# A change to a kernel

A Trainium2 kernel in raw Bass for eight cores. Each change is traced through the code before it is run; then its result is given, and at the end why.

## The inputs

From the reference program:

~~~python
D_MODEL = 1024
BATCH = 4
SEQ = 8192
DEPTH = 1
CHUNK = 64
MIX_WIDTH = D_MODEL
CONV_WIDTH = MIX_WIDTH // 2
CONV_GROUPS = 8
CONV_K = 3
GMLP_WIDTH = MIX_WIDTH - CONV_WIDTH
GMLP_HEADS = 8
GMLP_HEAD_DIM = GMLP_WIDTH // GMLP_HEADS
GMLP_BLOCK = 128
D_FF = 4 * D_MODEL
IN_PROJ = 3 * CONV_WIDTH + 2 * GMLP_WIDTH
EPS = 1e-6
kernel_name = "hybrid_conv_gmlp_parallel_block"
def setup_inputs(seed: int = 0) -> dict:
    key = jax.random.key(seed)
    ks = jax.random.split(key, 16)
    f32 = jnp.float32
    nrm = lambda k, shape, scale: (jax.random.normal(k, shape, f32) * scale)
    return {
        "x": jax.random.normal(ks[0], (BATCH, SEQ, D_MODEL), f32),
        "norm1_g": 1.0 + nrm(ks[1], (DEPTH, D_MODEL), 0.02),
        "w_in": nrm(ks[2], (DEPTH, D_MODEL, IN_PROJ), D_MODEL ** -0.5),
        "conv_w": nrm(ks[3], (DEPTH, CONV_WIDTH, CONV_K), CONV_K ** -0.5),
        "gmlp_ln_g": 1.0 + nrm(ks[4], (DEPTH, GMLP_WIDTH), 0.02),
        "gmlp_ln_b": nrm(ks[5], (DEPTH, GMLP_WIDTH), 0.02),
        "gmlp_ws": nrm(ks[6], (DEPTH, GMLP_HEADS, GMLP_BLOCK, GMLP_BLOCK), GMLP_BLOCK ** -0.5),
        "gmlp_bs": 1.0 + nrm(ks[7], (DEPTH, GMLP_HEADS, GMLP_BLOCK), 0.02),
        "out_norm_conv_g": 1.0 + nrm(ks[8], (DEPTH, CONV_WIDTH), 0.02),
        "out_norm_gmlp_g": 1.0 + nrm(ks[9], (DEPTH, GMLP_WIDTH), 0.02),
        "w_out": nrm(ks[10], (DEPTH, MIX_WIDTH, D_MODEL), MIX_WIDTH ** -0.5),
        "norm2_g": 1.0 + nrm(ks[11], (DEPTH, D_MODEL), 0.02),
        "w_up": nrm(ks[12], (DEPTH, D_MODEL, D_FF), D_MODEL ** -0.5),
        "w_down": nrm(ks[13], (DEPTH, D_FF, D_MODEL), D_FF ** -0.5),
        "final_g": 1.0 + nrm(ks[14], (D_MODEL,), 0.02),
    }
~~~

## The kernel

This version passes the check below. Parts that the changes do not touch are left out, as marked.

~~~python
import contextlib
import random
import numpy as np
import concourse.bass as bass
import concourse.mybir as mybir
from concourse.bass_utils import run_bass_kernel_spmd
F32 = mybir.dt.float32
BF16 = mybir.dt.bfloat16
F16 = mybir.dt.float16
ALU = mybir.AluOpType
AF = mybir.ActivationFunctionType
NCORES = 8
D = 1024
SEQ = 8192
BATCH = 4
TOK = SEQ * BATCH // NCORES
MT = 512
NMT = TOK // MT
NGRP = NMT // 2
EPS = 1e-6
NPRM = 52
HW = 32
KB = 1024
PG = 512
TH = 256
ENGS = ("pe", "act", "dve", "pool", "sp")
DMA_FIRST, DMA_LAT = 2.3, {"sp": 2.0, "act": 2.0, "pool": 3.5}
class Op:
    __slots__ = ("eng", "fn", "dma_key", "deps", "needs_inc", "sem", "semval", "waits", "idx", "occ", "dur",
                 "nbytes", "preds", "succs", "npred", "ready_t", "start", "finish", "key", "banks", "opens", "late",
                 "margin", "packet",
                 "fixed")
class Bank:
    def __init__(self, log):
        self.ops, self.left, self.phys = [], 0, None
        self.full, self.seeded = True, False
        log.append(self)
    def __getitem__(self, ix):
        return Late(self, lambda t: t[ix])
    def keys(self):
        return [("ps", id(self))]
class Late:
    def __init__(self, bank, fn):
        self.bank, self.fn = bank, fn
    def rearrange(self, *a, **k):
        return Late(self.bank, lambda t: self.fn(t).rearrange(*a, **k))
    def ap(self):
        return self.fn(self.bank.phys)
def real(x):
    return x.ap() if isinstance(x, Late) else x
class Queues:
    def __init__(self, rate=310e3):
        self.rate, self.t, self.work = rate, DMA_FIRST, {"sp": [], "pool": []}
    def drain(self, work, until):
        t, end = self.t, {"sp": self.t, "pool": self.t}
        a, b = work["sp"], work["pool"]
        while (a or b) and t < until:
            heads = [q[0] for q in (a, b) if q]
            total = sum(h[1] for h in heads)
            step = min(min(h[0] / h[1] for h in heads) * total / self.rate, until - t)
            t += step
            for n, q in (("sp", a), ("pool", b)):
                if q:
                    q[0][0] -= step * self.rate * q[0][1] / total
# ... lines 65 to 68 left out
    def issue(self, eng, t, nbytes, weight):
        if t > self.t:
            self.drain(self.work, t)
            self.t = t
        self.work[eng].append([float(nbytes), weight])
        return self.drain({q: [list(x) for x in w] for q, w in self.work.items()}, 1e9)[eng] + DMA_LAT[eng]
class Sched:
    def __init__(self):
        self.ops = []
        self.last_w = {}
        self.readers = {}
    def add(self, eng, fn, reads=(), writes=(), occ=0.1, dur=None, dma_key=None, nbytes=0, key=None, banks=(), margin=0.0,
            packet=1.0):
        op = Op()
        op.margin, op.packet = margin, packet
        op.eng, op.fn, op.dma_key, op.idx, op.nbytes = eng, fn, dma_key, len(self.ops), nbytes
        op.occ = occ
        op.dur = occ + 0.09 if dur is None else dur
        op.key, op.fixed = op.idx if key is None else key, key is not None
        op.banks = banks
        op.opens = None
        for b in banks:
            if not b.ops:
                op.opens = b
            b.ops.append(op)
            b.left += 1
        op.deps, op.needs_inc, op.sem, op.semval, op.waits = [], False, None, None, []
# ... lines 96 to 106 left out
        for k in reads:
            self.readers.setdefault(k, []).append(op)
        for k in writes:
            self.last_w[k] = op
            self.readers[k] = []
        deps.pop(id(op), None)
        op.deps = list(deps.values())
        self.ops.append(op)
        return op
    def schedule(self, phys, rounds=8, tries=120):
# ... lines 117 to 121 left out
        for t in range(tries + 1):
            if t:
                for o, k in best[5].items():
                    o.key = k if o.fixed else k + rnd.gauss(0, 0.3)
            for _ in range(3 if t else rounds + 1):
                for op, deps in base:
                    op.deps = deps
                    for b in op.banks:
                        b.left = len(b.ops)
                keys = {op: op.key for op, _ in base}
                order = self.place([op for op, _ in base], phys)
                if len(order) < len(base):
                    break
                est = max(o.finish for o in order)
                times = {o: (o.start, o.finish) for o in order}
                goal = sum(self.replay(order, d) for d in draws) / len(draws)
                if best is None or goal < best[0]:
                    best = (goal, order, [(o, o.deps) for o in order],
# ... lines 140 to 186 left out
        def dur(o):
            return o.dur if o.dma_key is None else o.occ + o.nbytes / dma_rate + DMA_LAT[o.eng] + 2 * o.margin
# ... lines 189 to 212 left out
    def place(self, ops, phys, lat=0.12):
# ... lines 214 to 231 left out
        while True:
            best = None
            for e in ENGS:
# ... lines 235 to 239 left out
                def ready_at(o):
                    if o.opens is None:
                        return o.ready_t
                    if len(free) <= reserve and o.idx > unopened[max(0, min(len(free), len(unopened)) - 1)]:
                        return 1e9
                    return max(o.ready_t, soon_full if o.opens.seeded else soon)
                horizon = max(t_free[e], min(ready_at(o) for o in lst))
                if horizon >= 1e9:
# ... lines 248 to 270 left out
            if op.dma_key is not None:
                op.finish = queues.issue(op.eng, st + op.occ, op.nbytes, op.packet) + op.margin
            else:
                op.finish = st + op.dur - op.occ + occ
            order.append(op)
            for b in op.banks:
                b.left -= 1
                if b.left == 0:
                    last = [o for o in b.ops if o.eng != "pe"] + [o for o in b.ops if o.eng == "pe"][-1:]
                    free.append([b.phys, max(o.finish for o in b.ops) + lat, last, b.full])
            for sc in op.succs:
                sc.npred -= 1
                sc.ready_t = max(sc.ready_t, op.finish + lat)
                if sc.npred == 0:
                    ready[sc.eng].append(sc)
        return order
    def resolve(self):
        keys = []
        for op in self.ops:
            op.waits = [d for d in op.deps if not (d.eng == "pe" and op.eng == "pe")]
            for d in op.waits:
                d.needs_inc = True
            if op.dma_key is not None:
                op.needs_inc = True
                if op.dma_key not in keys:
                    keys.append(op.dma_key)
        return keys
    def assign(self, eng_sems, dma_sems):
        cnt = {e: 0 for e in ENGS}
        dcnt = {}
        for op in self.ops:
            if op.dma_key is not None:
                dcnt[op.dma_key] = dcnt.get(op.dma_key, 0) + 16
                op.sem, op.semval = dma_sems[op.dma_key], dcnt[op.dma_key]
            elif op.needs_inc:
                cnt[op.eng] += 1
                op.sem, op.semval = eng_sems[op.eng], cnt[op.eng]
        self.final_dma = dict(dcnt)
# ... lines 309 to 325 left out
                ins.then_inc(op.sem, 1)
class Arena:
    def __init__(self, nc, base):
        self.nc, self.base = nc, base
    def buf(self, name, off, shape, dt):
        esz = 4 if dt == F32 else 2
        n = int(np.prod(shape))
        t = self.nc.alloc_sbuf_tensor_at(name, [128] + list(shape), dt, offset=self.base + off)
        return Buf(t, off, n * esz // (shape[0] if len(shape) > 1 else 1))
class Buf:
    def __init__(self, t, off, stride):
        self.t, self.off, self.stride = t, off, stride
    def __getitem__(self, ix):
        return self.t[ix]
    def keys(self, i=0, n=1):
        a = self.off + i * self.stride
        b = self.off + (i + n) * self.stride
        return [("sb", p) for p in range(a // PG, (b + PG - 1) // PG)]
    def cols(self, i, n, lo, hi):
        return [("sb", p) for j in range(i, i + n) for p in
                range((self.off + j * self.stride + lo) // PG, (self.off + j * self.stride + hi + PG - 1) // PG)]
def build_program():
    nc = bass.Bass("TRN2", target_bir_lowering=False)
    S = Sched()
    def din(name, shape):
        return nc.dram_tensor(name, shape, F32, kind="ExternalInput").ap()
    xT = din("xT", [NMT, 128, 8 * MT])
    xq = din("xq", [NMT, 128, 4, 4 * TH])
    xh = din("xh", [128, 8, HW])
    prm_d = din("prm", [128, NPRM])
    bsf_d = din("bsf", [128, 4, 128])
    wst_d = din("wst", [128, 8, 128])
    win_d = din("win", [5, 2, 128, 2048])
    wo_d = din("wo", [2, 128, 4 * 1024])
    wup_d = din("wup", [16, 128, 2048])
    wdn_d = din("wdn", [16, 128, 2048])
    oT = nc.dram_tensor("oT", [NMT, 128, 8 * MT], F32, kind="ExternalOutput").ap()
    x1_d = nc.dram_tensor("x1_s", [NMT, 128, 8 * MT], F32, kind="Internal").ap()
    es = contextlib.ExitStack()
    with es:
        base = (nc.sbuf_base + 1023) // 1024 * 1024
        ar = Arena(nc, base)
        PS = [es.enter_context(nc.psum_tensor(f"PS{i}", [128, MT], F32)) for i in range(8)]
        PRM = ar.buf("PRM", 0, [NPRM], F32)
        ONESD = ar.buf("ONESD", 256, [128], BF16)
        ONESE = ar.buf("ONESE", 512, [128], BF16)
        ONE1 = ar.buf("ONE1", 768, [64], F16)
        SMALL = ar.buf("SMALL", 1 * KB, [64], F32)
        IDN = ar.buf("IDN", 1280, [2, 128], F16)
        BIAS = ar.buf("BIAS", 2 * KB, [4, 128], F32)
        WST = ar.buf("WST", 4 * KB, [8, 128], F16)
        BIASK = BIAS.keys(0, 4)
        EPST = SMALL[:, 0:1]
        LNS, LNR, WMEAN, MSV = SMALL[:, 4:8], SMALL[:, 8:12], SMALL[:, 16:24], SMALL[:, 24:28]
        EPS2T = SMALL[:, 1:2]
        o = 6
        WV, WC, WX, WU, WB = [ar.buf(f"WIN{i}", (o + 14 * i) * KB, [7, 4, TH], F16) for i in range(5)]
        WIN = [WV, WU, WC, WX, WB]
        HD = ar.buf("HD", (o + 70) * KB, [4, 4, TH], F16)
        HR = [ar.buf("HR0", (o + 152) * KB, [4, 4, TH], F16), ar.buf("HR1", (o + 78) * KB, [4, 4, TH], F16)]
        WO = ar.buf("WO", (o + 86) * KB, [7, 4, MT], F16)
        YN = ar.buf("YN", (o + 114) * KB, [7, 4, TH], F16)
        Z = ar.buf("Z", (o + 128) * KB, [4, 640], F32)
        YA = ar.buf("YA", (o + 138) * KB, [4, MT], F32)
        VH = ar.buf("VH", (o + 146) * KB, [4, MT], F16)
        RSX = ar.buf("RSX", (o + 150) * KB, [MT], F32)
        V = ar.buf("V", (o + 160) * KB, [4, MT], F32)
        XQ = ar.buf("XQ", (o + 160) * KB, [4, 4, TH], BF16)
        YB = ar.buf("YB", (o + 168) * KB, [4, MT], F32)
        OB = [ar.buf(f"OB{i}", (o + 176 + 8 * i) * KB, [4, MT], F32) for i in range(2)]
        T = ar.buf("T", (o + 192) * KB, [4, TH], F32)
        DUMP = [ar.buf(f"DUMP{i}", (o + 192 + i) * KB, [MT], BF16) for i in range(2)]
        SQ = ar.buf("SQ", (o + 192) * KB, [4, MT], BF16)
        RSY = ar.buf("RSY", (o + 196) * KB, [MT], F32)
        MSB = [ar.buf(f"MSB{i}", (o + 198 + i) * KB, [MT], BF16) for i in range(2)]
        H2 = ar.buf("H2", o * KB, [7, 4, MT], F16)
        RING = [ar.buf(f"RING{i}", (o + 28 + 7 * i) * KB, [7, 4, 128], F16) for i in range(6)]
        A2 = ar.buf("A2", (o + 70) * KB, [8, 7, MT], BF16)
        SN = [ar.buf(f"SN{i}", (o + 132 + 6 * i) * KB, [3, MT], F32) for i in range(3)]
        SN4 = ar.buf("SN4", (o + 150) * KB, [MT], F32)
        RS2 = [ar.buf(f"RS2{i}", (o + 126 + 2 * i) * KB, [MT], F32) for i in range(3)]
        XS = [ar.buf(f"XS{i}", (o + 152 + 4 * i) * KB, [2, MT], F32) for i in range(2)]
        FSQ = [ar.buf(f"FSQ{i}", (o + a) * KB, [2, MT], BF16) for i, a in enumerate((160, 162, 152, 154))]
        RSL = [ar.buf(f"RSL{i}", (o + 164 + 2 * i) * KB, [MT], F32) for i in range(2)]
        EM = [ar.buf(f"EM{i}", (2 + i) * KB, [MT], BF16) for i in range(4)]
        R = [ar.buf("RA", (o + 168) * KB, [8, MT], F32), ar.buf("RB", (o + 184) * KB, [8, MT], F32)]
        assert base + (o + 200) * KB <= nc.sbuf_top
        XH = YB[:, 0, 0:8 * HW].rearrange("p (k j) -> p k j", k=8)
        RSH = YB[:, 1, 0:HW]
        CH = YB[:, 2, 0:4 * HW].rearrange("p (c j) -> p c j", c=4)
        ZH = YB[:, 3, 0:4 * HW].rearrange("p (c j) -> p c j", c=4)
        HQ = [ar.buf("HQ0", (o + 138) * KB, [8, HW], BF16), ar.buf("HQ1", (o + 139) * KB, [8, HW], F16)]
        SQH, HH = HQ[0][:, :, :], HQ[1][:, :, :]
        WSB = [ar.buf(f"WSB{i}", (o + 176 + 2 * i) * KB, [MT], F32) for i in range(3)]
        BSF = WSB[2][:, :].rearrange("p (c i) -> p c i", c=4)
        WSF = [WSB[i][:, :].rearrange("p (h i) -> p h i", h=4) for i in range(2)]
        G1, G2, GF, GCONV, GGM, GLN, BLN, CW = 0, 8, 16, 24, 28, 32, 36, 40
        CONST, ONES = [("const",)], [("const0",)]
        def pcol(b, k):
            return PRM[:, b + k:b + k + 1]
        rot = {}
        def nxt(name, n):
            v = rot.get(name, 0)
            rot[name] = (v + 1) % n
            return v
        banks = []
        def bank8(full=True):
            b = Bank(banks)
            b.full = full
            return b
        def pe(bank, mms, reads):
            def fn(e):
                ins = None
                for (o_, l, r, st, sp) in mms:
                    ins = e.matmul(real(o_), lhsT=l, rhs=r, start=st, stop=sp, skip_group_check=True)
                return ins
            occ = sum(max(r.shape[-1], 64) for (_o, _l, r, _s, _p) in mms) / 2370.0
            S.add("pe", fn, reads=reads, writes=bank.keys(), occ=occ, dur=occ + 0.2, banks=[bank])
        def act(out, in_, func, reads, writes, n=MT, **kw):
            aps = sum(1 for v in kw.values() if not isinstance(v, (int, float)))
            S.add("act", lambda e: e.activation(out=real(out), in_=real(in_), func=func, **kw), reads=reads,
                  writes=writes, occ=(n / 1.2 + 100 + 70 * aps) / 1000, dur=(n / 1.2 + 290 + 70 * aps) / 1000,
                  banks=[v.bank for v in (in_, out) if isinstance(v, Late)])
        def fork(src, dst):
            dst.seeded = True
            act(dst[:, :], src[:, :], AF.Identity, src.keys(), dst.keys())
        def dve(fn, reads, writes, n=MT, rate=1, src=None):
            S.add("dve", fn, reads=reads, writes=writes, occ=(n / rate + 90) / 960,
                  dur=(n / rate + 237) / 960, banks=[src.bank] if isinstance(src, Late) else [])
        def tt(out, in0, in1, op, reads, writes, n=MT, rate=1):
            dve(lambda e: e.tensor_tensor(out=out, in0=real(in0), in1=in1, op=op), reads, writes, n, rate, in0)
        def stt(out, in0, scalar, in1, op0, op1, reads, writes, n=MT):
            dve(lambda e: e.scalar_tensor_tensor(out=out, in0=real(in0), scalar=scalar, in1=in1, op0=op0, op1=op1),
                reads, writes, n + 53, 1, in0)
        def scale(ap, col, keys, n):
            dve(lambda e: e.tensor_scalar(out=ap, in0=ap, scalar1=col, scalar2=None, op0=ALU.mult), keys + CONST,
                keys, n, 4)
        def dma(eng, out, in_, reads, writes, dkey, nbytes, key=None, margin=0.5, packet=1.0, **kw):
            S.add(eng, lambda e: e.dma_start(out=out, in_=in_, **kw), reads=reads, writes=writes, dma_key=dkey,
                  nbytes=nbytes, occ=0.6 if eng == "sp" else 1.0, key=key, margin=margin, packet=packet)
        def rstd(out_ap, bank, n, writes, power=-0.5, eps=EPST):
            act(out_ap, bank[:, 0:n], AF.Ln, bank.keys() + ONES, writes, n=n, bias=eps, scale=1.0)
            act(out_ap, out_ap, AF.Exp, writes, writes, n=n, scale=power)
        def halve(q, n):
            h = n // 2
            tt(q[:, 0:h, :], q[:, 0:h, :], q[:, h:n, :], ALU.add, q.keys(0, n), q.keys(0, h), n=h * MT, rate=2)
        def stats(src, q, ones, extra):
            bank = bank8()
            for j in (0, 2):
                act(q[:, j:j + 2, :], src[:, j:j + 2, :], AF.Square, src.keys(j, 2), q.keys(j, 2), n=2 * MT)
            halve(q, 4)
            pe(bank, [(bank[:, :], ones[:, :], v, j == 0, j == 2) for j, v in enumerate((q[:, 0, :], q[:, 1, :], extra[:, :]))],
               q.keys(0, 2) + extra.keys() + ONES)
            return bank
        def first(n=[-1000]):
            n[0] += 1
            return n[0]
        def load_x(m, chain=None, n=2):
            for j in range(0, 4, n):
                after = [] if chain is None else chain[-3]
                landed = [("landed", "x", m, j)]
                dma("pool", HR[m % 2][:, j:j + n, :, :], xq[m, :, j:j + n, :].rearrange("p q (k t) -> p q k t", k=4),
                    after, HR[m % 2].keys(j, n) + landed, ("xl", m % 2, j), 4 * 128 * 1024 * n,
                    key=first() if m < 2 else None, margin=0.5 if m < 2 else 2.0, packet=1.7)
                if chain is not None:
                    chain.append(landed)
        QUAD = ((3, 2), (4, 1))
        def h_sums(m):
            v = HR[m % 2]
            tt(HD[:, 0:2, :, :], v[:, 0:2, :, :], v[:, 1:3, :, :], ALU.subtract, v.keys(0, 3), HD.keys(0, 2), n=8 * TH,
               rate=2)
            tt(HD[:, 2, :, :], HD[:, 1, :, :], v[:, 0, :, :], ALU.subtract, HD.keys(1) + v.keys(0), HD.keys(2), n=4 * TH,
               rate=2)
            tt(HD[:, 3, :, :], v[:, 3, :, :], HD[:, 2, :, :], ALU.add, HD.keys(2) + v.keys(3), HD.keys(3), n=4 * TH,
               rate=2)
        def form(m, b):
            h, i = (HD, (0, 2, 5, 6).index(b)) if b in (0, 2, 5, 6) else (HR[m % 2], b - 1)
            return h[:, i, :, :], h.keys(i)
# ... lines 504 to 518 left out
        def halo():
            act(SQH, XH, AF.Square, YB.keys(0), HQ[0].keys(), n=256)
            bank = bank8(False)
            pe(bank, [(bank[:, 0:HW], ONESD[:, :], SQH[:, k, :], k == 0, k == 7) for k in range(8)],
               HQ[0].keys() + ONES)
            rstd(RSH, bank, HW, YB.keys(1))
            tt(HH, XH, RSH.unsqueeze(1).broadcast_to([128, 8, HW]), ALU.mult, YB.keys(0, 2), HQ[1].keys(), n=8 * HW)
        WQ = ((0, 3), (1, 2))
        def halo_part(w, read):
            bank = bank8(False)
            pe(bank, [(bank[:, HW * c:HW * (c + 1)], w[:, WQ[k // 4][c // 2], k % 4, 128 * (c % 2):128 * (c % 2) + 128],
                       HH[:, k, :], k == 0, k == 7) for c in range(4) for k in range(8)], HQ[1].keys() + w.keys(0, 4))
            read(bank[:, 0:4 * HW].rearrange("p (c j) -> p c j", c=4), bank)
        def halo_c():
            halo_part(WC, lambda v, b: act(CH, v, AF.Identity, b.keys(), YB.keys(2), n=4 * HW))
        def halo_x():
            halo_part(WX, lambda v, b: tt(ZH, v, CH, ALU.mult, b.keys() + YB.keys(2), YB.keys(3), n=4 * HW))
            dve(lambda e: e.tensor_copy(out=Z[:, :, 126:128], in_=ZH[:, :, HW - 2:HW]), YB.keys(3),
                [k for c in range(4) for k in Z.cols(c, 1, 504, 512)], n=8)
        def quad(b, i, h, off=0):
            lo = off + TH * h
            return b[:, 2 * i:2 * i + 2, lo:lo + TH], b.cols(2 * i, 2, 4 * lo, 4 * (lo + TH))
        def two(bank):
            return bank[:, :].rearrange("p (u t) -> p u t", u=2)
        def copy(dst, bank):
            act(dst[0], two(bank), AF.Identity, bank.keys(), dst[1])
        def plus(dst, bank):
            tt(dst[0], two(bank), dst[0], ALU.add, bank.keys() + dst[1], dst[1])
        def times(dst, bank):
            tt(dst[0], two(bank), dst[0], ALU.mult, bank.keys() + dst[1], dst[1])
# ... lines 549 to 564 left out
        def tprod(m, w):
            def prod(bank, p, first, last):
                a, b = p
                h, hk = form(m, b)
                pe(bank, [(bank[:, TH * u:TH * (u + 1)], w[:, a, k, 128 * u:128 * (u + 1)], h[:, k, :],
                           first and u == 0 and k == 0, last and k == 3) for u in range(2) for k in range(4)],
                   hk + w.keys(a))
            return prod
        def plain(w, evac):
            for oc in range(4):
                bank = bank8()
                for kk in range(2):
                    for h in range(2):
                        q, i = WQ[kk][oc // 2], QUAD[kk][h] - 1
                        pe(bank, [(bank[:, TH * h:TH * (h + 1)], w[:, q, k, 128 * (oc % 2):128 * (oc % 2) + 128],
                                   HR[0][:, i, k, :], kk == 0 and h == 0 and k == 0, kk == 1 and k == 3) for k in range(4)],
                           HR[0].keys(i) + w.keys(q))
                evac(oc, bank)
        def plain_v():
            for t in range(4):
                bank = bank8()
                for kk in range(2):
                    i, u = QUAD[kk][t // 2] - 1, 128 * (t % 2)
                    w, wk = ((WV[:, 0:4:3, :, :], WV.keys(0) + WV.keys(3)), (WV[:, 1:3, :, :], WV.keys(1, 2)))[kk]
                    pe(bank, [(bank[:, :], HR[0][:, i, k, u:u + 128], w[:, :, k, :], kk == 0 and k == 0, kk == 1 and k == 3)
                              for k in range(4)], HR[0].keys(i) + wk)
                act(V[:, t, :], bank[:, :], AF.Identity, bank.keys(), V.keys(t))
        def stage_v(m):
            def vprod(bank, p, first, last):
                a, b = p
                h, hk = form(m, b)
                pe(bank, [(bank[:, TH * u:TH * (u + 1)], h[:, k, 128 * u:128 * (u + 1)], WV[:, a, k, :],
                           first and u == 0 and k == 0, last and k == 3) for u in range(2) for k in range(4)],
                   hk + WV.keys(a))
            def vq(i, h):
                return V[:, 2 * h:2 * h + 2, TH * i:TH * (i + 1)], V.cols(2 * h, 2, 4 * TH * i, 4 * TH * (i + 1))
            if m:
                unit(vprod, lambda b: copy(vq(0, 0), b), lambda b: copy(vq(1, 0), b),
                     vq(0, 1), vq(1, 1))
            else:
                plain_v()
            for hh in range(2):
# ... lines 607 to 616 left out
        def gated(m, w, y):
            if m == 0:
                o_ = 128 if y is Z else 0
                plain(w, lambda c, b: tt(y[:, c, o_:o_ + MT], b[:, :], y[:, c, o_:o_ + MT], ALU.mult,
                                         b.keys() + y.cols(c, 1, 4 * o_, 4 * o_ + 2048),
                                         y.cols(c, 1, 4 * o_, 4 * o_ + 2048)))
                return
            t1, t2 = (T[:, 0:2, :], T.keys(0, 2)), (T[:, 2:4, :], T.keys(2, 2))
            off = 128 if y is Z else 0
            unit(tprod(m, w), lambda b: times(quad(y, 0, 0, off), b), lambda b: times(quad(y, 1, 0, off), b), t1, t2)
            v = y[:, :, off + TH:off + 2 * TH]
            k = y.cols(0, 4, 4 * (off + TH), 4 * (off + 2 * TH))
            tt(v, T[:, :, :], v, ALU.mult, T.keys(0, 4) + k, k, n=2 * MT)
        def stage_c(m):
            if m == 0:
                return plain(WC, lambda c, b: act(Z[:, c, 128:640], b[:, :], AF.Identity, b.keys(),
                                                  Z.cols(c, 1, 512, 2560)))
            unit(tprod(m, WC), lambda b: copy(quad(Z, 0, 0, 128), b), lambda b: copy(quad(Z, 1, 0, 128), b),
                 quad(Z, 0, 1, 128), quad(Z, 1, 1, 128))
        def stage_x(m):
# ... lines 637 to 647 left out
            act(Z[:, :, 126:128], Z[:, :, 638:640], AF.Identity, [k for c in range(4) for k in Z.cols(c, 1, 2552, 2560)],
                [k for c in range(4) for k in Z.cols(c, 1, 504, 512)], n=8)
        def stage_s(m):
            for c in range(4):
                bS = bank8()
                pe(bS, [(bS[64 * hh:64 * hh + 64, t * 128:(t + 1) * 128],
                         VH[:, t, (2 * c + hh) * 64:(2 * c + hh + 1) * 64], WST[:, 2 * c + hh, :], t == 0, True)
                        for t in range(4) for hh in range(2)], VH.keys(0, 4) + WST.keys(0, 8))
                bias_b = BIAS[:, c, :].unsqueeze(1).broadcast_to([128, 4, 128])
                stt(YB[:, c, :].rearrange("p (t i) -> p t i", t=4), bS[:, :].rearrange("p (t i) -> p t i", t=4),
                    pcol(GLN, c), bias_b, ALU.mult, ALU.add, bS.keys() + BIASK + CONST, YB.keys(c))
        def y_norm(m, src, quads):
            rstd(RSY[:, :], stats(src, SQ, ONESE, MSB[m % 2]), MT, RSY.keys(), eps=EPS2T)
            for i, q in enumerate(quads):
                ts = slice(i * TH, (i + 1) * TH)
                tt(YN[:, q, :, :], src[:, :, ts], RSY[:, ts].unsqueeze(1).broadcast_to([128, 4, TH]), ALU.mult,
                   src.keys(0, 4) + RSY.keys(), YN.keys(q), n=2 * MT)
        def y_norms(m):
            y_norm(m, YA, QUAD[0])
            y_norm(m, YB, QUAD[1])
            tsum(lambda i, j, d: YN[:, i:j:d, :, :], lambda j: YN.keys(j), 2 * MT)
        def out_proj(m):
            for dc in (0, 2):
                def prod(bank, p, first, last):
                    a, b = p
                    pe(bank, [(bank[:, TH * u:TH * (u + 1)], WO[:, a, k, (dc + u) * 128:(dc + u + 1) * 128],
                               YN[:, b, k, :], first and u == 0 and k == 0, last and k == 3)
                              for u in range(2) for k in range(4)],
                       YN.keys(b) + WO.keys(a))
                ob = OB[dc // 2]
                unit(prod, lambda b: copy(quad(ob, 0, 0), b), lambda b: copy(quad(ob, 1, 0), b), quad(ob, 0, 1),
                     quad(ob, 1, 1))
                for i, j in enumerate((dc // 2, dc // 2 + 2)):
                    rows = ob[:, 2 * i:2 * i + 2, :]
                    def part(a):
                        return a[m, :, 2 * MT * j:2 * MT * (j + 1)].rearrange("p (k t) -> p k t", k=2)
                    dma("pool", rows, part(xT), ob.keys(2 * i, 2), ob.keys(2 * i, 2), ("xa", j), 4 * 128 * 2 * MT,
                        accum_op=ALU.add)
                    dma("sp", part(x1_d), rows, ob.keys(2 * i, 2), [("x1", m, j)], ("xs", j), 4 * 128 * 2 * MT)
        def wsum(p, n):
            tt(p[:, 4, :, :], p[:, 3, :, :], p[:, 2, :, :], ALU.add, p.keys(2, 2), p.keys(4), n=4 * n, rate=2)
            tt(p[:, 3:6:2, :, :], p[:, 0:1, :, :].broadcast_to([128, 2, 4, n]), p[:, 3:5, :, :], ALU.subtract,
               p.keys(0) + p.keys(3, 2), p.keys(3) + p.keys(5), n=8 * n, rate=2)
            tt(p[:, 6, :, :], p[:, 1, :, :], p[:, 5, :, :], ALU.add, p.keys(1) + p.keys(5), p.keys(6), n=4 * n, rate=2)
        def wsum_pe(w):
            for slot, terms in ((4, (3, 2)), (5, (0, -3, -2)), (6, (1, 0, -3, -2)), (3, (0, -3))):
                for hf in (0, 2):
                    bank = bank8()
                    pe(bank, [(bank[:, :], IDN[:, int(t < 0), :], w[:, abs(t), hf:hf + 2, :], i == 0, i == len(terms) - 1)
                              for i, t in enumerate(terms)],
                       [x for t in terms for x in w.keys(abs(t))] + [("idn", 0), ("idn", 1)])
                    act(w[:, slot, hf:hf + 2, :], bank[:, :].rearrange("p (k n) -> p k n", k=2), AF.Identity, bank.keys(),
                        w.keys(slot))
        P1, P2, P3, P4, P5, P6, P7 = (0, 3), (1, 4), (6, 1), (2, 6), (4, 2), (5, 5), (3, 0)
        RG = len(RING)
        def wslot():
            return nxt("ring", RG)
        def load_w(n):
            s, i = wslot(), plan[n]
            p = RING[s]
            dma("pool", p[:, 0:4, :, :], (wup_d if i < 16 else wdn_d)[i % 16].rearrange("p (a k n) -> p a k n", a=4, k=4),
                [], p.keys(0, 4), ("wl", s), 4 * 128 * 2048, margin=3.0, packet=1.7)
            wsum(p, 128)
            return s
        def tsum(v, kf, n, done=[]):
            tt(v(0, 3, 2), v(1, 3, 1), v(2, 4, 1), ALU.subtract, kf(1) + kf(2) + kf(3), kf(0) + kf(2), n=2 * n, rate=2)
            tt(v(5, 6, 1), v(2, 3, 1), v(1, 2, 1), ALU.subtract, kf(1) + kf(2), kf(5), n=n, rate=2)
            tt(v(6, 7, 1), v(4, 5, 1), v(5, 6, 1), ALU.add, kf(4) + kf(5), kf(6) + done, n=n, rate=2)
        def h2_part(g, h):
            m, ms, bank = 2 * g + h, RSL[h], bank8()
            for j in range(4):
                i = nxt("xs", 2)
                xs, f = XS[i], FSQ[min(j, 1)]
                src = x1_d[m, :, 2 * MT * j:2 * MT * (j + 1)].rearrange("p (k t) -> p k t", k=2)
                dma("sp", xs[:, :, :], src, [("x1", m, j)], xs.keys(0, 2), ("xsl", i), 4 * 128 * 2 * MT, margin=4.0)
                for k in (2 * j, 2 * j + 1):
                    q = QUAD[k // 4][h]
                    act(H2[:, q, k % 4, :], xs[:, k % 2, :], AF.Identity, xs.keys(k % 2) + CONST, h2k(q, k % 4),
                        scale=pcol(G2, k))
                act(f[:, :, :], xs[:, :, :], AF.Square, xs.keys(0, 2), f.keys(0, 2), n=2 * MT)
                halve(f, 2)
                if j in (1, 2):
                    tt(FSQ[0][:, 0, :], FSQ[0][:, 0, :], f[:, 0, :], ALU.add, FSQ[0].keys(0) + f.keys(0), FSQ[0].keys(0),
                       rate=2)
                if j >= 2:
                    f = FSQ[j - 2]
                    pe(bank, [(bank[:, :], ONESD[:, :], f[:, 0, :], j == 2, j == 3)], f.keys(0) + CONST)
            act(ms[:, :], bank[:, :], AF.Identity, bank.keys() + CONST, ms.keys(), bias=EPST)
        def h2_stage(g):
            h2_part(g, 0)
            h2_part(g, 1)
            h2_sums()
        def h2_sums():
            tsum(lambda i, j, d: H2[:, i:j:d, :, :], h2k, 4 * MT)
        def h2k(q, k=None):
            a = H2.off + q * 4 * KB + (0 if k is None else k * KB)
            return [("sb", p) for p in range(a // PG, (a + (4 * KB if k is None else KB)) // PG)]
        def a2k(q, j):
            a = A2.off + (q * 7 + j) * KB
            return [("sb", p) for p in range(a // PG, (a + KB) // PG)]
        def load_r(g, o_, pace=[]):
            for h in range(2):
                m = 2 * g + h
                dma("sp", R[h][:, o_::4, :], x1_d[m].rearrange("p (k t) -> p k t", k=8)[:, o_::4, :],
                    [("x1", m, o_ // 2), ("x1", m, 2 + o_ // 2)] + pace, R[h].keys(o_) + R[h].keys(o_ + 4), ("rl", h, o_),
                    4 * 128 * 2 * MT, margin=4.0)
                if o_ == 0:
                    em = EM[2 * (g % 2) + h]
                    act(em[:, :], RSL[h][:, :], AF.Square, RSL[h].keys(), em.keys(), scale=(8.0 * EPS) ** 0.5)
                k = R[h].keys(o_) + R[h].keys(o_ + 4)
                tt(R[h][:, o_::4, :], R[h][:, o_::4, :], RSL[h][:, :].unsqueeze(1).broadcast_to([128, 2, MT]), ALU.mult,
                   k + RSL[h].keys(), k, n=2 * MT)
        def banks_acd():
            return bank8(), bank8(), bank8()
        def up_unit(q, s):
            bA, bC, bD = banks_acd()
            w = RING[s]
            def prod(bank, p, first, last):
                a, b = p
                pe(bank, [(bank[:, :], w[:, a, k, :], H2[:, b, k, :], first and k == 0, last and k == 3)
                          for k in range(4)], h2k(b) + w.keys(a))
            A, C, Dk = bA.keys(), bC.keys(), bD.keys()
            sn = SN[nxt("sn", 3)]
            def add(i, bank):
                tt(sn[:, i, :], bank[:, :], sn[:, i, :], ALU.add, bank.keys() + sn.keys(i), sn.keys(i))
            def snap(i, bank):
                act(sn[:, i, :], bank[:, :], AF.Identity, bank.keys(), sn.keys(i))
# ... lines 775 to 790 left out
            stt(A2[:, q, 1:3, :], sn[:, 0:2, :], 0.0, sn[:, 0:2, :], ALU.max, ALU.mult, sn.keys(0, 2),
                a2k(q, 1) + a2k(q, 2), n=2 * MT)
            tsum(lambda i, j, d: A2[:, q, i:j:d, :], lambda j: a2k(q, j), MT, [("up", q)])
        def winograd(prod, add, d1):
            bA, bC, bD = banks_acd()
# ... lines 796 to 810 left out
        def down_unit(o_, s0, s1):
            def prod(bank, p, first, last):
                a, b = p
                for hf, s in enumerate((s0, s1)):
                    w = RING[s]
                    pe(bank, [(bank[:, :], w[:, a, k, :], A2[:, 4 * hf + k, b, :], first and hf == 0 and k == 0,
                               last and hf == 1 and k == 3) for k in range(4)],
                       [x for k in range(4) for x in a2k(4 * hf + k, b)] + w.keys(a))
            def addr(h, d_, bank):
                tt(R[h][:, d_, :], bank[:, :], R[h][:, d_, :], ALU.add, bank.keys() + R[h].keys(d_),
                   R[h].keys(d_))
            winograd(prod, addr, o_)
        def final(g):
            rss = []
            for h in range(2):
                b, rs = R[h], RS2[nxt("rs", 3)]
                rss.append(rs)
                sq = FSQ if g < NGRP - 1 or h == 0 else FSQ[2:]
                bank, em = bank8(), EM[2 * (g % 2) + h]
                pe(bank, [(bank[:, :], ONESD[:, :], em[:, :], True, False)], em.keys() + CONST)
                for j in range(4):
# ... lines 832 to 837 left out
                    if j >= 2:
                        f = sq[j - 2]
                        pe(bank, [(bank[:, :], ONESD[:, :], f[:, 0, :], False, j == 3)], f.keys(0) + CONST)
                    if g == NGRP - 1:
                        for k in (j, j + 4):
                            act(b[:, k, :], b[:, k, :], AF.Identity, b.keys(k) + CONST, b.keys(k), scale=pcol(GF, k))
                rstd(rs[:, :], bank, MT, rs.keys(), eps=0.0)
            def piece(j, after):
                for h in range(2):
                    b, rs, m = R[h], rss[h], 2 * g + h
                    bk = b.keys(j) + b.keys(j + 4)
                    if g == NGRP - 1:
                        tt(b[:, j::4, :], b[:, j::4, :], rs[:, :].unsqueeze(1).broadcast_to([128, 2, MT]), ALU.mult,
                           bk + rs.keys(), bk, n=2 * MT)
                    else:
                        for k in (j, j + 4):
                            stt(b[:, k, :], b[:, k, :], pcol(GF, k), rs[:, :], ALU.mult, ALU.mult,
                                b.keys(k) + rs.keys() + CONST + after, b.keys(k))
                    dma("sp", oT[m].rearrange("p (k t) -> p k t", k=8)[:, j::4, :],
                        b[:, j::4, :], bk, [("out", m, j)], ("os", h, j), 4 * 128 * 2 * MT)
            return piece
        dma("sp", XH, xh, [], YB.keys(0), ("misc", 4), 128 * KB, key=first())
        dma("sp", PRM[:, :], prm_d, [], [("prm",)], ("misc", 0), 4 * 128 * NPRM, key=first())
        gate = [[], [], []]
        load_x(0, gate, 1)
        def wload(dst, src, keys, name, nbytes):
            landed = [("landed",) + name]
            dma("pool", dst, src, gate[-3], keys + landed, ("w",) + name, nbytes, key=first(),
                packet=1.7)
            gate.append(landed)
        def consts(e):
            e.memset(ONESD[:, :], 1.0 / D)
            e.memset(ONESE[:, :], 1.0 / 512.0)
            e.memset(ONE1[:, :], 1.0)
            e.memset(EPS2T, EPS * EPS)
            e.memset(IDN[:, 0, :], 1.0)
            e.memset(IDN[:, 1, :], -1.0)
            return e.memset(EPST, EPS)
        S.add("dve", consts, writes=[("const0",)], occ=0.6)
        for i in range(2):
            S.add("pool", lambda e, i=i: e.affine_select(out=IDN[:, i, :], in_=IDN[:, i, :], pattern=[[-1, 128]],
                                                         compare_op=ALU.is_equal, fill=0.0, base=0, channel_multiplier=1),
                  reads=[("const0",)], writes=[("idn", i)], occ=0.4)
# ... lines 881 to 886 left out
        x_stats(0)
        def load_w_in(kind, half):
            w = WIN[kind]
            v = (w[:, 0:4:3, :, :], w[:, 1:3, :, :])[half]
            keys = (w.keys(0) + w.keys(3), w.keys(1, 2))[half]
            wload(v, win_d[kind, half].rearrange("p (a k n) -> p a k n", a=2, k=4), keys, ("in", kind, half), 1024 * KB)
            if kind:
                for k in range(4):
                    scale(v[:, :, k, :], pcol(G1, 4 * half + k), keys, MT)
        def mean_v():
            ks = list(range(8))
            def rows(k):
                return (WV[:, 0:4:3, k, :], WV.keys(0) + WV.keys(3)) if k < 4 else (WV[:, 1:3, k - 4, :], WV.keys(1, 2))
            for k in ks:
                act(DUMP[k % 2][:, :].rearrange("p (a n) -> p a n", a=2), rows(k)[0], AF.Identity, rows(k)[1],
                    DUMP[k % 2].keys() + [("wm", k)], n=MT + 170, accum_out=WMEAN[:, k:k + 1])
            dve(lambda e: e.tensor_scalar(out=WMEAN, in0=WMEAN, scalar1=-1.0 / 512.0, scalar2=None, op0=ALU.mult),
                [("wm", k) for k in ks], [("wm", k) for k in ks], n=8)
            for k in ks:
                dve(lambda e, k=k: e.tensor_scalar(out=rows(k)[0], in0=rows(k)[0], scalar1=WMEAN[:, k:k + 1],
                                                   scalar2=pcol(G1, k), op0=ALU.add, op1=ALU.mult),
                    rows(k)[1] + [("wm", k)] + CONST, rows(k)[1], n=MT, rate=4)
        def load_kind(kind):
            load_w_in(kind, 0)
            load_w_in(kind, 1)
            if not kind:
                mean_v()
        def bias():
            for h in range(2):
                dve(lambda e, h=h: e.tensor_copy(out=WST[:, 4 * h:4 * h + 4, :], in_=WSF[h]), WSB[h].keys(),
                    WST.keys(4 * h, 4))
            dve(lambda e: e.memset(WST[64:128, :, 0:64], 0.0), WST.keys(0, 8), WST.keys(0, 8))
            bank = bank8(False)
            pe(bank, [(bank[64 * hh:64 * hh + 64, c * 128:(c + 1) * 128], ONE1[:, :], WST[:, 2 * c + hh, :], True, True)
                      for c in range(4) for hh in range(2)], WST.keys(0, 8) + CONST)
            tt(BIAS[:, :, :], bank[:, :].rearrange("p (c i) -> p c i", c=4),
               PRM[:, BLN:BLN + 4].unsqueeze(2).broadcast_to([128, 4, 128]), ALU.mult, bank.keys() + CONST, BIASK)
            tt(BIAS[:, :, :], BIAS[:, :, :], BSF, ALU.add, BIASK + WSB[2].keys(), BIASK)
        slots = []
        plan = [i for g in range(NGRP) for p in range(2) for i in
                [8 * p + q for q in range(8)] + [16 + 8 * p + q for q in range(8)]]
        pos = {"n": 0}
        def use(n):
            return [slots.pop(0) for _ in range(n)]
        def refill(n):
            for _ in range(n):
                if pos["n"] < len(plan):
                    slots.append(load_w(pos["n"]))
                    pos["n"] += 1
        def up(q):
            (s,) = use(1)
            up_unit(q, s)
            refill(1)
        for m in range(NMT):
            last = m + 1 == NMT
            if m == 0:
                load_kind(2)
                halo_c()
                stage_c(m)
                wsum_pe(WC)
                load_kind(3)
                halo_x()
                stage_x(m)
                wsum_pe(WX)
                load_kind(0)
                stage_v(m)
                wsum_pe(WV)
                after = gate[-3]
                for i, (dst, src) in enumerate(((WSF[0], wst_d[:, 0:4, :]), (WSF[1], wst_d[:, 4:8, :]), (BSF, bsf_d))):
                    dma("sp", dst, src, after, WSB[i].keys(), ("misc", i + 1), 256 * KB, key=first())
                load_kind(1)
                bias()
                load_kind(4)
                load_x(1, gate)
                for i, kk, mm in ((0, 0, 0), (1, 1, 0), (2, 1, 1), (3, 0, 1)):
                    wload(WO[:, i, :, :], wo_d[kk].rearrange("p (k n) -> p k n", k=4)[:, :, MT * mm:MT * (mm + 1)],
                          WO.keys(i), ("o", i), 1024 * KB)
            else:
                stage_v(m)
                y_norms(m - 1)
                stage_c(m)
            if not last:
                if m:
                    load_x(m + 1)
            else:
                h2_part(0, 0)
            if m:
                stage_x(m)
            stage_s(m)
            if m == 0:
                gated(m, WU, YB)
                wsum(WU, TH)
                gated(m, WB, YA)
                wsum(WB, TH)
                h_sums(1)
                x_stats(1)
                for i, kk in enumerate((0, 1, 1, 0)):
                    for k in range(4):
                        scale(WO[:, i, k, :], pcol(GCONV, 4 * kk + k), WO.keys(i), MT)
                wsum(WO, MT)
                continue
            if not last:
                x_stats(m + 1)
            if last:
                h2_part(0, 1)
                h2_sums()
                refill(2)
            gated(m, WU, YB)
            if last:
                refill(2)
            gated(m, WB, YA)
            if last:
                refill(2)
            out_proj(m - 1)
            if not last:
                h_sums(m + 1)
        y_norms(NMT - 1)
        out_proj(NMT - 1)
        piece = None
        for g in range(NGRP):
            for p in range(2):
                for q in range(8):
                    up(q)
                    if p == 0 and q % 2:
                        if piece is not None:
                            piece(q // 2, [("up", (1, 3, 5, 7)[q // 2])])
                        if g > 0:
                            load_r(g, q // 2)
                        else:
                            for o_ in ((0, 1), (2,), (3,))[q // 2 - 1]:
                                load_r(g, o_, [("up", q - 2)])
                if p == 1 and g + 1 < NGRP:
                    h2_stage(g + 1)
                for o_ in range(4):
                    sa, sb_ = use(2)
                    down_unit(o_, sa, sb_)
                    refill(2)
            piece = final(g)
        for j in range(4):
            piece(j, [])
        S.schedule(PS)
        dma_keys = S.resolve()
        eng_sems = {e_: es.enter_context(nc.semaphore(f"sem_{e_}")) for e_ in ENGS}
        dma_sems = {k: es.enter_context(nc.semaphore("dma_" + "_".join(str(x) for x in k))) for k in dma_keys}
        S.assign(eng_sems, dma_sems)
        block = es.enter_context(nc.Block())
        @block.tensor
        def _(e):
            S.emit("pe", e)
        @block.scalar
        def _(e):
            S.emit("act", e)
        @block.vector
        def _(e):
            S.emit("dve", e)
        @block.gpsimd
        def _(e):
            S.emit("pool", e)
        @block.sync
        def _(e):
            S.emit("sp", e)
            for k in dma_sems:
                if k[0] == "os":
                    e.wait_ge(dma_sems[k], S.final_dma[k])
    return nc
_CACHE = {}
def _host_inputs(inp):
# ... lines 1054 to 1056 left out
    def cols(v, n):
        return f(v).reshape(n, 128).T
# ... lines 1059 to 1091 left out
    for c in range(NCORES):
# ... lines 1093 to 1098 left out
        m = dict(shared)
        m["xT"] = np.ascontiguousarray(xc.reshape(NMT, MT, 8, 128).transpose(0, 3, 2, 1)).reshape(NMT, 128, 8 * MT)
        m["xq"] = np.ascontiguousarray(m["xT"].reshape(NMT, 128, 2, 4, 2, TH).transpose(0, 1, 2, 4, 3, 5)
                                       [:, :, [1, 0, 0, 1], [1, 1, 0, 0]]).reshape(NMT, 128, 4, 4 * TH)
        m["xh"] = np.ascontiguousarray(xh.T.reshape(8, 128, HW).transpose(1, 0, 2))
        maps.append(m)
    return maps
def kernel(**inputs):
    if "nc" not in _CACHE:
        _CACHE["nc"] = build_program()
    nc = _CACHE["nc"]
    maps = _host_inputs(inputs)
    res = run_bass_kernel_spmd(nc, maps, core_ids=list(range(NCORES)))
    out = np.empty((BATCH, SEQ, D), np.float32)
    for c in range(NCORES):
        b, half = c // 2, c % 2
        o = np.asarray(res.results[c]["oT"]).reshape(NMT, 128, 8, MT)
        out[b, half * TOK:(half + 1) * TOK, :] = o.transpose(0, 3, 2, 1).reshape(TOK, D)
    return out
~~~

## The check

Each version is built for the chip and then run in the instruction-level simulator with its race detector on. The run must end, and the outputs must be finite and agree with the reference within bounds. A version can fail by a data race, a semaphore race, a deadlock, NaN or inf, wrong values, a read of memory that it has not written, or a refusal by the build. The simulator fills memory that was never written with NaN and refuses most reads of bytes that still belong to an earlier tile.

## Change 1, to the kernel above

~~~diff
--- before.py
+++ after.py
@@ -21,6 +21,8 @@
 NPRM = 52
 HW = 32
 KB = 1024
+LAZY = NMT - 2
+RAW = 8
 PG = 512
 TH = 256
 ENGS = ("pe", "act", "dve", "pool", "sp")
@@ -359,6 +361,7 @@
     wo_d = din("wo", [2, 128, 4 * 1024])
     wup_d = din("wup", [16, 128, 2048])
     wdn_d = din("wdn", [16, 128, 2048])
+    w16_d = nc.dram_tensor("w16", [32, 128, 2048], F16, kind="Internal").ap()
     oT = nc.dram_tensor("oT", [NMT, 128, 8 * MT], F32, kind="ExternalOutput").ap()
     x1_d = nc.dram_tensor("x1_s", [NMT, 128, 8 * MT], F32, kind="Internal").ap()
     es = contextlib.ExitStack()
@@ -681,9 +684,14 @@
                     rows = ob[:, 2 * i:2 * i + 2, :]
                     def part(a):
                         return a[m, :, 2 * MT * j:2 * MT * (j + 1)].rearrange("p (k t) -> p k t", k=2)
-                    dma("pool", rows, part(xT), ob.keys(2 * i, 2), ob.keys(2 * i, 2), ("xa", j), 4 * 128 * 2 * MT,
-                        accum_op=ALU.add)
+                    if m < LAZY:
+                        dma("pool", rows, part(xT), ob.keys(2 * i, 2), ob.keys(2 * i, 2), ("xa", j), 8 * 128 * 2 * MT,
+                            accum_op=ALU.add)
                     dma("sp", part(x1_d), rows, ob.keys(2 * i, 2), [("x1", m, j)], ("xs", j), 4 * 128 * 2 * MT)
+        def residual(m, j, pace):
+            cs = slice(2 * MT * j, 2 * MT * (j + 1))
+            dma("pool", x1_d[m, :, cs], xT[m, :, cs], [("x1", m, j)] + pace, [("x1", m, j)], ("xr", m, j),
+                12 * 128 * 2 * MT, margin=4.0, accum_op=ALU.add)
         def wsum(p, n):
             tt(p[:, 4, :, :], p[:, 3, :, :], p[:, 2, :, :], ALU.add, p.keys(2, 2), p.keys(4), n=4 * n, rate=2)
             tt(p[:, 3:6:2, :, :], p[:, 0:1, :, :].broadcast_to([128, 2, 4, n]), p[:, 3:5, :, :], ALU.subtract,
@@ -705,8 +713,15 @@
         def load_w(n):
             s, i = wslot(), plan[n]
             p = RING[s]
-            dma("pool", p[:, 0:4, :, :], (wup_d if i < 16 else wdn_d)[i % 16].rearrange("p (a k n) -> p a k n", a=4, k=4),
-                [], p.keys(0, 4), ("wl", s), 4 * 128 * 2048, margin=3.0, packet=1.7)
+            copy = w16_d[i].rearrange("p (a k n) -> p a k n", a=4, k=4)
+            if n >= len(plan) // NGRP and i in saved:
+                dma("sp", p[:, 0:4, :, :], copy, [("w16", i)], p.keys(0, 4), ("wh", s), 2 * 128 * 2048, margin=3.0)
+            else:
+                dma("pool", p[:, 0:4, :, :], (wup_d if i < 16 else wdn_d)[i % 16].rearrange("p (a k n) -> p a k n", a=4, k=4),
+                    [], p.keys(0, 4), ("wl", s), 4 * 128 * 2048, margin=3.0, packet=1.7)
+                if RAW <= n < len(plan) // NGRP:
+                    saved.append(i)
+                    dma("sp", copy, p[:, 0:4, :, :], p.keys(0, 4), [("w16", i)], ("ws", s), 2 * 128 * 2048, margin=3.0)
             wsum(p, 128)
             return s
         def tsum(v, kf, n, done=[]):
@@ -922,7 +937,7 @@
             tt(BIAS[:, :, :], bank[:, :].rearrange("p (c i) -> p c i", c=4),
                PRM[:, BLN:BLN + 4].unsqueeze(2).broadcast_to([128, 4, 128]), ALU.mult, bank.keys() + CONST, BIASK)
             tt(BIAS[:, :, :], BIAS[:, :, :], BSF, ALU.add, BIASK + WSB[2].keys(), BIASK)
-        slots = []
+        slots, saved = [], []
         plan = [i for g in range(NGRP) for p in range(2) for i in
                 [8 * p + q for q in range(8)] + [16 + 8 * p + q for q in range(8)]]
         pos = {"n": 0}
@@ -1007,6 +1022,8 @@
             for p in range(2):
                 for q in range(8):
                     up(q)
+                    if g == 1 and p == 1:
+                        residual(LAZY + q // 4, q % 4, [("up", q)])
                     if p == 0 and q % 2:
                         if piece is not None:
                             piece(q // 2, [("up", (1, 3, 5, 7)[q // 2])])
~~~

### Trace

1. The diff, hunk by hunk.
   - Constants `LAZY = NMT - 2` and `RAW = 8`.
   - A new internal DRAM tensor `w16_d`, [32, 128, 2048] F16.
   - `out_proj`: the accumulating load of `xT` into `OB` now runs only for `m < LAZY`; its byte estimate doubles.
   - New `residual(m, j, pace)`: a pool DMA, DRAM to DRAM, `accum_op=ALU.add`, into `x1_d`, semaphore key `("xr", m, j)`.
   - `load_w`: a load from `w16_d` on sp (key `("wh", s)`), or the old load with an optional save from the ring slot to `w16_d` (key `("ws", s)`).
   - `saved` list created beside `slots`.
   - Main loop: `residual` is called in group 1, p = 1, after each `up(q)`.

2. Constants. TOK = 8192·4/8 = 4096, so NMT = 8, NGRP = 4, LAZY = 6. `NMT` is defined above `LAZY`. `saved` is a local of `build_program`, bound before the first `refill`, so the closure in `load_w` finds it.

3. Which blocks lack their residual after `out_proj`? m = 6 and m = 7, four column parts j each. The calls `residual(LAZY + q // 4, q % 4, ...)` give q = 0: (6,0); q = 3: (6,3); q = 4: (7,0); q = 7: (7,3). All eight (m, j) pairs occur once, in g = 1 only. No part is doubled and none is missing.

4. Do any readers of those blocks come before the residual? `h2_stage(g + 1)` runs at p = 1: g = 0 reads m = 2, 3; g = 1 reads m = 4, 5; g = 2 reads m = 6, 7. `load_r(g, ...)` reads m = 6, 7 at g = 3. `h2_part(0, ...)` in the last mixing block reads m = 0, 1. So the first reader of blocks 6 and 7 is the g = 2, p = 1 stage, recorded after the residual of g = 1. The residual lists `("x1", m, j)` in its writes, so `self.last_w[k] = op` makes it the producer that `h2_part` reads under that key. In `load_r`, `("x1", m, o_ // 2)` and `("x1", m, 2 + o_ // 2)` cover k = o_ and o_ + 4, parts k//2: the same keys.

5. Is the residual ordered after the store it adds to? It reads `("x1", m, j)`, written by the sp store under `("xs", j)`. For m = 6 the store is the seventh on that semaphore, value 112; for m = 7 it is 128. Could the m = 7 store's increments fill the m = 6 wait? The m = 7 store reads the same `OB` rows (j = 0 and 2 from OB0, 1 and 3 from OB1). Those rows are rewritten by `copy(quad(ob, ...))`, a writer of keys the m = 6 store reads, so that store must land first. The increments cannot mix.

6. With the accumulating load gone for m = 6, 7, what does the store wait for? It reads `ob.keys(2 * i, 2)`, last written by the evacuations in `unit`. Lines of `unit` are left out, but the former pool DMA depended on exactly those keys, and the store now does so directly. The dropped wait was for that DMA alone, which no longer exists for these blocks.

7. Legality of the residual DMA. An accumulate must be issued from GpSimd, which it is; the Trainium skill's DMA page treats accumulates into HBM as an existing form, warning only of another access to the same bytes in flight. The store has been waited for, the readers wait for the residual, and each (m, j) names disjoint columns 1024·j to 1024·j + 1023. Both sides are [128, 1024] F32, the same layout, every element named once. The eight `("xr", m, j)` semaphores are each used once, for 16.

8. `pace = [("up", q)]`: who writes it? `up_unit` ends with `tsum(..., [("up", q)])`, whose last `tt` writes `kf(6) + done`. `up(q)` is called just before, so the writer is the current pass. The next `up(q)` writer in g = 2 then also waits for the residual, an edge forward in program order, so no cycle.

9. Which weights are saved? `plan` has 128 entries, 32 per group. In the first group n = 0..7 gives i = 0..7, n = 8..15 gives 16..23, n = 16..23 gives 8..15, n = 24..31 gives 24..31. `RAW <= n < 32` saves i = 8..31. For n ≥ 32: i = 0..7 fails `i in saved` and takes the old load; the rest read `w16_d[i]`. At n = 40, i = 16, saved at n = 8. At n = 127, i = 31, saved at n = 31. Rows 0..7 of `w16_d` are never read.

10. Does the save hold the raw weights? `wsum` overwrites `p[:, 3]` through `p[:, 3:6:2]`. The save is added before `wsum` and reads `p.keys(0, 4)`; `wsum` writes `p.keys(3)`, so it is a write after that read. The construction of deps from readers is partly left out in `add`, but `self.readers.setdefault(k, []).append(op)` records the save, as it does every reader in the program. The later load brings back raw slots 0..3, and `wsum` then forms 3..6 anew. A saved already-summed slot 3 is thus excluded.

11. Dtypes and shapes. `RING` is F16 and `w16_d` is F16, so both sp transfers carry no cast, which the Trainium skill's DMA page would allow only from GpSimd. 2048 = 4·4·128 matches `p[:, 0:4, :, :]`. Each save has its own row, written once, under key `("w16", i)`, which the load reads.

12. Reuse of `("ws", s)` and `("wh", s)`. Slot = n mod 6: n = 8 and n = 14 both save from slot 2. The load n = 14 writes keys 0..3; the save of n = 8 remains a reader of keys 0..2 (keys 3's readers pass to `wsum`, which waited for it). So the first 16 has landed before the second save can start. For `wh`, a later load of slot s follows the matmuls reading it and `wsum`, which waited for the previous load. Mixed `wl` and `wh` loads follow the same slot order.

13. Space, semaphores and ends. SBUF is unchanged; `w16_d` is 16 MiB of DRAM. New semaphores: 8 + 6 + 6 = 20, on top of roughly 60 DMA and engine ones, against the 256 on the core, of which some are reserved. Every save is waited for by `wsum`, every residual by `h2_part`, so the final wait on `os` keys covers them transitively. sp now carries saves and loads behind one another, but `place` appends an op to the order only when `sc.npred` reaches 0, so queue order follows the dependencies and closes no circle.

14. Weighing. No step ends in a fault. The riskiest new access is the DRAM accumulate into `x1_d`, closed by `[("x1", m, j)] + pace, [("x1", m, j)]`, which puts it between the store and the reads of group 3. The second is saving before `wsum`, closed by reading `p.keys(0, 4)`. What remains is builder behaviour for the DRAM-to-DRAM accumulate and the left-out lines of `add`. The forecast is a pass.

Verdict before the run: it passes the check (chance of passing: 88 in 100).

### Result

The version passed the check. It also gave the right result on a Trainium2 chip.

## Why change 1 passed

A near version failed with a semaphore race:

~~~text
SemaphoreRace: SP (I-14839) waits for semaphore $174 dma_xr_0 >= 16, which can be met by Pool (I-14387) (incremented it to 16) and also by Pool (I-14399) (incremented it to 32): on hardware the wait may pass after either.
~~~

From that version to this one:

~~~diff
--- before.py
+++ after.py
@@ -691,5 +691,5 @@
         def residual(m, j, pace):
             cs = slice(2 * MT * j, 2 * MT * (j + 1))
-            dma("pool", x1_d[m, :, cs], xT[m, :, cs], [("x1", m, j)] + pace, [("x1", m, j)], ("xr", j),
+            dma("pool", x1_d[m, :, cs], xT[m, :, cs], [("x1", m, j)] + pace, [("x1", m, j)], ("xr", m, j),
                 12 * 128 * 2 * MT, margin=4.0, accum_op=ALU.add)
         def wsum(p, n):
~~~

The place most easily broken is the completion count of the new residual DMAs. `residual(6, j)` and `residual(7, j)` carry different waits, `("up", j)` and `("up", j + 4)`, and touch different blocks of `x1_d`. No printed dependency makes the second wait for the first. Both are issued from Pool, but the Trainium skill's DMA page states that DMAs on one queue or engine are not ordered at completion, and asks for one semaphore per in-flight slot.

The line that keeps it right is the key `("xr", m, j)`: eight keys, eight semaphores, each raised once to 16. A reader in `h2_part` or `load_r` that waits for 16 can be satisfied only by its own block's add.

The near version used `("xr", j)`. There both blocks raised `dma_xr_0`, and the message reports that the SP wait for 16 could be met by either of two Pool increments. Under that key only the adds of (6, 0) and (7, 0) raise `dma_xr_0`, so these are the two increments; the waiter is likely the `h2_part` load of block 6. The rule comes from the message and agrees with the skill page.

Other reused keys are safe by data: the stores under `("xs", j)` share `OB` rows, and `("ws", s)` and `("wh", s)` share a ring slot, so each transfer waits for the one before it.

The trace in hindsight. The forecast was right. Step 7 decided it with the eight `("xr", m, j)` semaphores "each used once, for 16", though it did not say that the two adds of one j are unordered; step 14 ranked the data order of the add as the risk instead. One phrase in step 7 is false: "warning only of another access to the same bytes in flight". The Trainium skill also warns of a destination element named more than once in an accumulating DMA; the same step does check that each is named once. Steps 6, 10 and 13 leaned on left-out lines of `unit`, `add` and `place`. The result settles the doubt left in step 14: the DRAM-to-DRAM accumulate builds, passes the check and gave the right result on a chip.

To carry over. When a change adds DMAs that signal completion, check for each semaphore key whether two of its transfers can be in flight together; if nothing makes the second wait for the first and some wait counts only one of them, each needs its own semaphore, even on one issuing queue.
